# A change to a kernel

A Trainium2 kernel in Tile. Each change is traced through the code before it is run; then its result is given, and at the end why.

## The inputs

From the reference program:

~~~python
D_MODEL = 2048
BATCH = 1
SEQ = 256
DEPTH = 1
CHUNK = 64
Q_BLOCK = 128
D_PLE = 256
EPS = 1e-6
POOL_WIDTH = D_MODEL // 2
POOL_WINDOWS = (2, 4, 8, 16)
POOL_GROUPS = len(POOL_WINDOWS)
POOL_GROUP_WIDTH = POOL_WIDTH // POOL_GROUPS
V_HEAD = 128
MLA_HEADS = (D_MODEL // 2) // V_HEAD
MLA_WIDTH = MLA_HEADS * V_HEAD
QK_NOPE = 128
QK_ROPE = 64
QK_HEAD = QK_NOPE + QK_ROPE
Q_LORA = 512
KV_LORA = 512
ROPE_THETA = 10000.0
MIX_WIDTH = POOL_WIDTH + MLA_WIDTH
IN_COLS = POOL_WIDTH + Q_LORA + KV_LORA + QK_ROPE
PEER_HEADS = 8
PEER_NKEYS = 128
PEER_EXPERTS = PEER_NKEYS * PEER_NKEYS
PEER_DKEY = 256
PEER_HALF = PEER_DKEY // 2
PEER_TOPK = 16
PEER_TOK_BLOCK = 128
N_ATT_HEADS = 8
HEAD_DIM = 128
ATT_WIDTH = N_ATT_HEADS * HEAD_DIM
MOBA_BLOCK = 256
MOBA_TOPK = 3
Q_CHUNK = 128
N_SGU_GROUPS = 8
SGU_GROUP_DIM = 128
SGU_WIDTH = N_SGU_GROUPS * SGU_GROUP_DIM
SGU_CHUNK = 128
IN_WIDTH = 4 * ATT_WIDTH + 3 * SGU_WIDTH + 2 * D_MODEL
NEG_INF = -1e30
def setup_inputs(seed=0):
    out = dict(first_inputs(seed))
    for name, value in second_inputs(seed + 1).items():
        if name != "x":
            out[name + "_2"] = value
    return out
def setup_inputs(seed=0):
    import zlib
    import numpy as np
    out = dict(_drawn_inputs(seed))
    spreads = {}
    factors = {'mix_norm_gain': 3.028,
     'q_lat_gain': 8.0,
     'kv_lat_gain': 6.671,
     'q_norm_gain': 8.0,
     'k_norm_gain': 7.377,
     'ple_norm_gain': 193.078,
     'norm_g_2': 8.0,
     'q_norm_g_2': 34.932,
     'k_norm_g_2': 90.876,
     'sgu_norm_g_2': 24.292,
     'b_spatial_2': 9.861,
     'ffn_norm_gain': 4.114}
    for name, (base, spread) in spreads.items():
        noise = np.random.default_rng([zlib.crc32(name.encode()), seed]).standard_normal(out[name].shape)
        drawn = base * np.exp(spread * noise) if base else spread * noise
        out[name] = __import__('jax').numpy.asarray(drawn.astype(out[name].dtype))
    for name, factor in factors.items():
        out[name] = (out[name] * factor).astype(out[name].dtype)
    return out
~~~

## The kernel

This version passes the check below. Parts that the changes do not touch are left out, as marked.

~~~python
# ... lines 1 to 4 stand in the diff
import concourse.tile as tile
from concourse import mybir
from concourse._compat import with_exitstack
from concourse.masks import make_identity
F32 = mybir.dt.float32
F32R = mybir.dt.float32r
BF16 = mybir.dt.bfloat16
I32 = mybir.dt.int32
U32 = mybir.dt.uint32
AF = mybir.ActivationFunctionType
OP = mybir.AluOpType
AX = mybir.AxisListType.X
EPS = 1e-6
GC1 = math.sqrt(2.0 / math.pi)
GC3 = GC1 * 0.044715
NEG = -3.0e38
# ... lines 21 to 28 stand in the diff
    def add(self, g):
        self.gens.append(g)
    def one(self):
        if not self.gens:
            return 0.0
        try:
            c = next(self.gens[0])
            return 1.0 if c is None else c
        except StopIteration:
            self.gens.pop(0)
            return 0.0
    def run(self, budget):
        self.credit = min(self.credit, 0.0) + budget
        while self.credit > 0 and self.gens:
            self.credit -= self.one()
    def drain(self):
        while self.gens:
            self.one()
        self.credit = 0.0
class Stream:
    def __init__(self):
        self.steps, self.ip, self.im = [], 0, 0
    def prep(self):
        while self.ip < len(self.steps) and self.ip <= self.im + self.steps[self.ip].la:
            if sum(s.nw for s in self.steps[self.im:self.ip + 1]) > WB:
                break
            self.steps[self.ip].prep()
            self.ip += 1
    def adv(self, n, bg=None, budget=1.0):
        for _ in range(n):
            self.prep()
            self.steps[self.im].mm()
            self.im += 1
            if bg is not None:
                bg.run(budget)
def pipelined(stages, n, cost):
    for i in range(n + len(stages) - 1):
# ... lines 66 to 68 left out
        yield cost
@with_exitstack
def tile_kernel(ctx: ExitStack, tc: tile.TileContext, A, out, dbg=None):
    nc = tc.nc
    V, S, T, G, SP = nc.vector, nc.scalar, nc.tensor, nc.gpsimd, nc.sync
    PS = bass.MemoryType.PSUM
    dbg = dbg or {}
    const = ctx.enter_context(tc.tile_pool(name="const", bufs=1))
    wp = ctx.enter_context(tc.tile_pool(name="wp", bufs=1))
    xp = ctx.enter_context(tc.tile_pool(name="xp", bufs=1))
    psp = ctx.enter_context(tc.tile_pool(name="psp", bufs=4, space=PS))
    ctx.enter_context(tc.manual_schedule())
    def raw_tile():
        return wp.tile([128, 2048], F32, tag="raw", name="raw", bufs=3)
    def wh_tile():
        return wp.tile([128, 1024], F32R, tag="wh", name="wh", bufs=WB)
    def wl_tile():
        return wp.tile([128, 1024], F32R, tag="wl", name="wl", bufs=WB)
    def bank(tag):
        return psp.tile([128, 512], F32, tag=tag, name=tag)
# ... lines 89 to 91 left out
    def split(hi, lo, src):
        S.activation(hi, src, AF.Copy)
        V.tensor_tensor(lo, src, hi.bitcast(F32), op=OP.subtract)
    def split_scaled(parts):
        for hi, lo, src, col in parts:
            S.activation(hi, src, AF.Copy, scale=col)
        for hi, lo, src, col in parts:
# ... lines 99 to 103 left out
        V.tensor_scalar(m, ssq, inv, EPS, op0=OP.mult, op1=OP.add)
        V.tensor_scalar(ti, m.bitcast(I32), 1, None, op0=OP.logical_shift_right)
        V.tensor_scalar(y.bitcast(I32), ti, -1.0, 1597463007.0, op0=OP.mult, op1=OP.add)
        yield 0.5
        for _ in range(3):
# ... lines 109 to 113 left out
    ident = const.tile([128, 128], F32, name="ident")
# ... lines 115 to 123 left out
    pt = bank("ms")
# ... lines 125 to 128 left out
    def gains_dma():
# ... lines 130 to 142 left out
        ):
            dst = g2t[r0:r0 + n, :]
# ... lines 145 to 153 left out
        pt = bank("ms")
# ... lines 155 to 160 left out
        return bass.AP(tensor=ap.tensor, offset=ap.offset, ap=[[0, 128], [1, n]])
    junk = const.tile([128, 512], BF16, name="junk")
    strm = Stream()
    bg = Background()
    class GStep:
        def __init__(self, g, k):
            self.g, self.k = g, k
            self.la = 3
            self.nw = 2 if g.ncols > 1024 else 1
        def prep(self):
            g, k = self.g, self.k
            if k % g.kper == 0:
                n = min(g.kper, g.nk - k)
                raw = raw_tile()[:, :n * g.ncols].rearrange("p (k c) -> p k c", k=n)
                if g.blocked:
                    r0 = k // 8 * 1024
                    src = g.W[r0:r0 + 1024].rearrange("(q b i) c -> q i b c", q=4, b=8)
                    for q in range(4):
                        SP.dma_start(raw[32 * q:32 * q + 32],
                                     src[q][:, k % 8:k % 8 + n, g.col0:g.col0 + g.ncols])
                else:
                    src = g.W[(g.k0 + k) * 128:(g.k0 + k + n) * 128, g.col0:g.col0 + g.ncols]
                    SP.dma_start(raw, src.rearrange("(k p) c -> p k c", p=128))
                g.raw = raw
            raw = g.raw[:, k % g.kper, :]
            self.w = []
            cut = g.chunks[0][1] if self.nw == 2 else g.ncols
            for b0, b1 in ((0, cut), (cut, g.ncols))[:self.nw]:
                hi, lo = wh_tile()[:, :b1 - b0], wl_tile()[:, :b1 - b0]
                split(hi, lo, raw[:, b0:b1])
                self.w += [(hi[:, c0 - b0:c0 - b0 + sz], lo[:, c0 - b0:c0 - b0 + sz]) for c0, sz in g.chunks
                           if b0 <= c0 < b1]
        def mm(self):
            g, k = self.g, self.k
            if k == 0:
                g.acc = [[bank(g.tags[c]) for c in range(len(g.chunks))] for tb in range(2)]
            first, last = k == 0, k == g.nk - 1
            for tb in range(2):
                xh, xl = g.lhs(k, tb)
                for c, (c0, sz) in enumerate(g.chunks):
                    hi, lo = self.w[c]
                    o = g.acc[tb][c][:, :sz]
                    T.matmul(o, xh, hi, start=first, stop=False)
                    T.matmul(o, xh, lo, start=False, stop=False)
                    T.matmul(o, xl, hi, start=False, stop=last)
            if last:
                for tb in range(2):
                    for c, (c0, sz) in enumerate(g.chunks):
                        g.evac(tb, c0, sz, g.acc[tb][c][:, :sz])
                if g.after:
                    g.after()
    class Group:
        pass
    C1024 = [(0, 512), (512, 512)]
    def gemm(W, nk, col0, chunks, lhs, evac, k0=0, kper=2, tags=("acc", "acc", "ms"), after=None, blocked=False):
        g = Group()
        g.W, g.nk, g.col0, g.chunks, g.lhs, g.evac, g.k0, g.kper, g.tags, g.after, g.blocked = (
            W, nk, col0, chunks, lhs, evac, k0, kper, tags, after, blocked)
        g.ncols = sum(s for _, s in chunks)
        for k in range(nk):
            strm.steps.append(GStep(g, k))
    xt = {}
    def new_xt():
        xt["h"] = xp.tile([128, 16, 256], F32R, tag="xh", name="xh")
        xt["l"] = xp.tile([128, 16, 256], F32R, tag="xl", name="xl")
    def lhs_pair(hi, lo):
        return lambda k, tb: (hi()[:, k, tb * 128:(tb + 1) * 128], lo()[:, k, tb * 128:(tb + 1) * 128])
    lhs_x = lhs_pair(lambda: xt["h"], lambda: xt["l"])
    home = {}
    def transposed(src, col, hi, lo, j, n=2, blocked=False):
        pt = bank("ms")
# ... lines 232 to 249 left out
    def flat(t):
        return t.rearrange("p a b -> p (a b)")
# ... lines 252 to 261 left out
    pending = {n: [] for n in ssp}
    def squares_gen(name, after=None):
# ... lines 264 to 302 left out
    def ev_h(base, ss=None):
# ... lines 304 to 341 left out
    strm.ip = 1
# ... lines 343 to 345 left out
    X = {}
    def setup_pool():
# ... lines 348 to 356 left out
        for g, w in enumerate((2, 4, 8, 16)):
# ... lines 358 to 360 left out
            for c0, c1 in ((0, 256), (256, 384)):
                b = band[:, g, c0:c1]
                G.affine_select(b, b, pattern=[[1, c1 - c0]], compare_op=OP.is_ge, fill=0.0, base=0,
                                channel_multiplier=-1)
                G.affine_select(b, b, pattern=[[-1, c1 - c0]], compare_op=OP.is_ge, fill=0.0, base=w - 1,
                                channel_multiplier=1)
# ... lines 367 to 371 left out
        for tb in range(2):
# ... lines 373 to 423 left out
    bg.drain()
# ... lines 425 to 435 left out
        for tb in range(2):
# ... lines 437 to 441 left out
    for _ in range(16):
# ... lines 443 to 445 left out
    bg.drain()
# ... lines 447 to 478 left out
        for tb in range(2):
# ... lines 480 to 487 left out
        V.tensor_tensor(dst, x, cb, op=OP.mult)
        V.tensor_tensor(tmp, x, sb, op=OP.mult)
# ... lines 490 to 492 left out
        pt = bank("ms")
# ... lines 494 to 498 left out
        pt = bank("ms")
# ... lines 500 to 513 left out
        for tb in range(2):
# ... lines 515 to 532 left out
        for tb in range(2):
# ... lines 534 to 536 left out
        for tb in range(2):
# ... lines 538 to 540 left out
        for tb in range(2):
# ... lines 542 to 562 left out
    def probs_T(pool, s0, s1):
        pt = bank("ms")
# ... lines 565 to 568 left out
        S.activation(pT, pt[:, 0:384], AF.Copy)
        return pT
    odone = [0]
    def att_gen():
        rq, kv = rqk["rq"], L["kv"]
        sv, nv, pv = {}, {}, {}
        def scores(hd):
            r, i = 64 * (hd % 2), hd // 2
            ps = bank("ms")
            for tb in range(2):
                n = 128 * (tb + 1)
                o = ps[:, tb * 256:tb * 256 + n]
# ... lines 581 to 583 left out
            sv[hd] = [mx.tile([128, 256], F32, tag=f"s{tb}", name=f"s{tb}", bufs=3) for tb in range(2)]
            nv[hd] = [softmax(mx, sv[hd][tb], ps[:, tb * 256:tb * 256 + 128 * (tb + 1)], rq[:, tb, hd:hd + 1], mask1,
# ... lines 586 to 591 left out
        def outs(hd):
            po = bank("ms")
            T.matmul(po[:, 0:256], kv[:, 0, hd, 128:256], pv[hd][:, 0:256], start=True, stop=False)
            T.matmul(po[:, 128:256], kv[:, 1, hd, 128:256], pv[hd][:, 256:384], start=False, stop=True)
            split(ot["h"][:, hd, :], ot["l"][:, hd, :], po[:, 0:256])
            odone[0] = hd + 1
        yield from pipelined((scores, exps, probs, outs), 8, 1.9)
    strm.adv(8, setup, 1.2)
    setup.drain()
# ... lines 601 to 604 left out
    L["wpool"] = raw_tile().rearrange("p (g k c) -> p g k c", g=4, k=2)
    SP.dma_start(L["wpool"], A["w_pool"][0].rearrange("g (k p) c -> p g k c", p=128))
    strm.adv(4, bg, 1.0)
    strm.prep()
    for _ in pool_gen():
        bg.one()
    bg.drain()
# ... lines 612 to 615 left out
    for k in range(8):
        while odone[0] <= k:
            bg.one()
        strm.adv(1, bg, 1.5)
    bg.drain()
    dump("oth", ot["h"].bitcast(F32))
    strm.adv(2)
    new_xt()
    bg.add(xt_gen("ffn", 0, 4))
    bg.add(squares_gen("ffn"))
    strm.adv(6, bg, 1.1)
    bg.drain()
    bg.add(xt_gen("ffn", 4, 8))
# ... lines 629 to 634 stand in the diff
    p2 = ExitStack()
    tk = p2.enter_context(tc.tile_pool(name="tk", bufs=1))
# ... lines 637 to 648 stand in the diff
    def g2(shape, dt=F32, name="g2"):
        return tk.tile(shape, dt, tag="g2", name=name, bufs=5)
    iota = tk.tile([128, 16], F32, name="iota")
    G.iota(iota, pattern=[[1, 16]], base=0, channel_multiplier=0, allow_small_or_imprecise_dtypes=True)
    r_bc = tk.tile([128, 256], F32, name="r_bc")
    iotaf = tk.tile([128, 128], F32, name="iotaf")
    G.iota(iotaf, pattern=[[1, 128]], base=0, channel_multiplier=0, allow_small_or_imprecise_dtypes=True)
    eT = tk.tile([128, 2, 256], F32, name="eT")
    gT = tk.tile([128, 256], F32, name="gT")
    vsel2 = [tk.tile([128, 8, 16], F32, name=f"vsel{s}") for s in range(2)]
    i122 = [[tk.tile([128, 8, 16], F32, name=f"i{s}{b}") for s in range(2)] for b in range(2)]
# ... lines 660 to 665 stand in the diff
        def __init__(self, f):
            self.f = f
            self.nf = NF if f < NFU else 0
            self.nw = 1 if self.nf == 8 else 2
            self.la = 1
            self.uT = None
            steps[f] = self
        def load(self):
            e = self.f * 128
            raw = raw_tile().rearrange("p (g c) -> p g c", g=4)
            src = A["expert_u"][0, e:e + 128, :].rearrange("(g j) (s q c) -> s q j g c", g=4, s=2, q=4)
            for i in range(8):
                s, q = i // 4, i % 4
                SP.dma_start(raw[32 * q:32 * q + 32, :, 256 * s:256 * s + 256], src[s, q])
            self.raw = raw
        def turn(self):
            self.load()
            uT = big.tile([128, 16, 4, 32], F32, tag="uT", name="uT", bufs=2)
            V.transpose(uT.rearrange("p b g j -> p g b j"), self.raw.rearrange("p g (b i) -> p g b i", i=32))
            self.uT = uT.rearrange("p b g j -> p (b g j)")
        def prep(self):
            if self.uT is None:
                self.turn()
            n = (16 - self.nf) * 128 // self.nw
            self.u = []
            for i in range(self.nw):
                hi, lo = wh_tile()[:, :n], wl_tile()[:, :n]
                S.activation(hi, self.uT[:, self.nf * 128 + i * n:self.nf * 128 + (i + 1) * n], AF.Copy)
                self.u.append((hi, lo))
            if self.f + 1 < NE:
                steps[self.f + 1].turn()
            for i, (hi, lo) in enumerate(self.u):
# ... lines 698 to 704 stand in the diff
            for k in range(self.nf, 16):
                hi, lo = self.u[(k - self.nf) // per]
                c = slice((k - self.nf) % per * 128, ((k - self.nf) % per + 1) * 128)
                T.matmul(acc, hi[:, c], xt["h"][:, k, :], start=(k == 0), stop=False)
                T.matmul(acc, hi[:, c], xt["l"][:, k, :], start=False, stop=False)
                T.matmul(acc, lo[:, c], xt["h"][:, k, :], start=False, stop=(k == 15))
            u_finish()
            a = t1(F32, "ga")
            S.activation(a, acc, AF.Square)
            V.scalar_tensor_tensor(a, a, GC1 / GC3, acc, op0=OP.add, op1=OP.mult)
            pend.append((self.f, acc, a))
    pend = []
    def u_finish():
        if not pend:
            return
# ... lines 720 to 776 stand in the diff
        S.dma_start(sk[:, 8:16], A["sub_k2"][0].rearrange("h n d -> n h d"))
        yield
        pt = bank("ms")
        for tb in range(2):
            T.transpose(pt[:, tb * 128:(tb + 1) * 128], rr["ffn"][:, tb:tb + 1].to_broadcast([128, 128]), ident)
        V.tensor_copy(r_bc, pt[:, 0:256])
        yield
        yield
        yield
        for j in range(4):
            pt = bank("ms")
            for i in range(4):
                T.transpose(pt[:, i * 128:(i + 1) * 128], sk[:, 4 * j + i, :], ident)
            S.activation(skT[:, 4 * j:4 * j + 4, :].rearrange("p a b -> p (a b)"), pt, AF.Copy)
            yield
    def p_gen():
        pin = g2([128, 2, 256], name="pin")
        S.dma_start(pin, A["p"][0, 0].rearrange("(b p) c -> p b c", p=128))
        PP["h"] = g2([128, 2, 256], F32R, "pph")
        PP["l"] = g2([128, 2, 256], F32R, "ppl")
        yield 3.0
        pt = bank("ms")
        for kk in range(2):
            for tb in range(2):
                T.transpose(pt[:, kk * 256 + tb * 128:kk * 256 + (tb + 1) * 128],
                            pin[:, tb, kk * 128:(kk + 1) * 128], ident)
        split(flat(PP["h"]), flat(PP["l"]), pt)
        yield
    def scores_gen(grp):
        for h2 in range(2):
            qT = []
            for i in range(2):
                hd = 2 * h2 + i
                pt = bank("ms")
                for side in range(2):
                    for tb in range(2):
                        c0 = hd * 256 + side * 128
                        T.transpose(pt[:, side * 256 + tb * 128:side * 256 + (tb + 1) * 128],
                                    pq2[grp][:, tb, c0:c0 + 128], ident)
                t = g2([128, 2, 256], name="qT")
                S.activation(t.rearrange("p a b -> p (a b)"), pt, AF.Copy)
                qT.append(t)
                yield 0.5
            for tb in range(2):
                ps = bank("ms")
                for i in range(2):
                    for side in range(2):
# ... lines 824 to 833 stand in the diff
        V.max_index(idx[:, 0:8], vals[:, 0:8], src)
        V.match_replace(tmp, vals[:, 0:8], src, NEG)
        V.max(vals[:, 8:16], tmp)
        V.max_index(idx[:, 8:16], vals[:, 8:16], tmp)
    def topk_pair(tb, h0, s):
        vsel, i12, csel = vsel2[tb], i122[tb], csel2[tb]
        for i in range(2):
            hd = h0 + i
            v12 = tk.tile([128, 2, 16], F32, tag="v12", name="v12", bufs=2)
            ix = tk.tile([128, 2, 16], U32, tag="ix", name="ix", bufs=2)
            for side in range(2):
                top16(v12[:, side], ix[:, side], s[:, 2 * i + side, :], 128)
                S.activation(i12[side][:, hd, :], ix[:, side], AF.Copy)
                yield 1.05
            cand = g2([128, 16, 16], name="cand")
            V.tensor_tensor(cand, v12[:, 0][:, :, None].to_broadcast([128, 16, 16]),
                            v12[:, 1][:, None, :].to_broadcast([128, 16, 16]), op=OP.add)
            top16(vsel[:, hd], csel[:, hd], cand.rearrange("p a b -> p (a b)"), 256)
            yield 2.1
# ... lines 853 to 860 stand in the diff
            else:
                V.tensor_scalar(rc, ci, 15, None, op0=OP.bitwise_and)
            V.tensor_copy(rf.rearrange("p a b -> p (a b)"), rc)
            for h2 in range(4):
                oh = g2([128, 2, 16, 16], name="oh")
                hs = slice(2 * h2, 2 * h2 + 2)
                V.tensor_tensor(oh, rf[:, hs][:, :, :, None].to_broadcast([128, 2, 16, 16]),
                                iota[:, None, None, :].to_broadcast([128, 2, 16, 16]), op=OP.is_equal)
                V.tensor_tensor(oh, oh, i12[side][:, hs][:, :, None, :].to_broadcast([128, 2, 16, 16]), op=OP.mult)
                V.tensor_reduce(esel[side][:, 32 * h2:32 * h2 + 32].rearrange("p (a b) -> p a b", a=2), oh, AX, OP.add)
                yield 1.9
        g3 = gsel.rearrange("p (a b) -> p a b", a=8)
        V.tensor_tensor(g3, vsel, vsel[:, :, 0:1].to_broadcast([128, 8, 16]), op=OP.subtract)
        S.activation(gsel, gsel, AF.Exp)
        sm = tk.tile([128, 8], F32, tag="sm", name="sm", bufs=2)
        V.tensor_reduce(sm, g3, AX, OP.add)
        V.reciprocal(sm, sm)
        V.scalar_tensor_tensor(g3, g3, 0.5, sm[:, :, None].to_broadcast([128, 8, 16]), op0=OP.mult, op1=OP.mult)
        yield 4.0
        pt = bank("ms")
        for i, src in enumerate((esel[0], esel[1], gsel)):
            T.transpose(pt[:, i * 128:(i + 1) * 128], src, ident)
        tt = slice(tb * 128, (tb + 1) * 128)
        S.activation(eT[:, 0, tt], pt[:, 0:128], AF.Copy)
        S.activation(eT[:, 1, tt], pt[:, 128:256], AF.Copy, scale=-1.0)
        S.activation(gT[:, tt], pt[:, 256:384], AF.Copy)
        dump(f"e1_{tb}", esel[0])
        dump(f"e2_{tb}", esel[1])
        dump(f"g_{tb}", gsel)
        yield
    def gate_gen(t0, cost):
        def one_hots(b):
            o1 = tk.tile([128, 4, 128], F32, tag="o1", name="o1", bufs=3)
            o2 = tk.tile([128, 4, 128], F32, tag="o2", name="o2", bufs=3)
            for j in range(4):
                t = 4 * b + j
                S.activation(o2[:, j], iotaf, AF.Square, bias=eT[:, 1, t:t + 1])
# ... lines 898 to 924 stand in the diff
            V.tensor_tensor(x[k], xt["h"][:, k, :].bitcast(F32), xt["l"][:, k, :].bitcast(F32), op=OP.add)
            V.tensor_tensor(x[k], x[k], r_bc, op=OP.mult)
        def parts(k):
            split(xt["h"][:, k, :], xt["l"][:, k, :], x.pop(k))
        x = {}
        yield from pipelined((scaled, parts), 16, 1.0)
    strm.adv(2)
    for _ in range(4):
        bg.one()
        strm.adv(1)
    bg.drain()
    bg.add(sk_gen())
    xs = Background()
    xs.add(xs_gen())
    for k in range(6, 16):
        bg.one()
        if k >= 8:
            xs.one()
            if k == 15:
                xs.one()
        strm.adv(1)
    bg.drain()
# ... lines 947 to 969 stand in the diff
            S.activation(t, ps, AF.Tanh, scale=rhalf[:, tb:tb + 1])
            c = base + c0
            gated.append((t, pp[:, tb, c:c + sz], h[:, tb, c:c + sz]))
            pending["n2"].append((tb, c))
        return f
    gated = []
    def add_gated():
        for t, proj, d in gated:
            V.scalar_tensor_tensor(t, t, 1.0, proj, op0=OP.add, op1=OP.mult)
# ... lines 979 to 987 stand in the diff
    def t8(dt=F32):
        return b8.tile([128, 2048], dt, tag="b8", name="b8", bufs=9)
    B = {}
    def nat(n):
        return B[n].rearrange("p (b c) -> p b c", b=2)
    def get(n, tb):
        return B[n].rearrange("p (b h d) -> p b h d", b=2, d=128)[:, tb]
    def ev_plain(n):
        def f(tb, c0, sz, ps):
            if n not in B:
                B[n] = t8()
            S.activation(nat(n)[:, tb, c0:c0 + sz], ps, AF.Copy, scale=r2[:, tb:tb + 1])
        return f
    def ev_tanh(n):
        def f(tb, c0, sz, ps):
            if n not in B:
                B[n] = t8()
            S.activation(nat(n)[:, tb, c0:c0 + sz], ps, AF.Tanh, scale=r2h[:, tb:tb + 1])
        return f
    def gelu_gen(n):
        for tb in range(2):
            for c in range(2):
                x = nat(n)[:, tb, c * 512:(c + 1) * 512]
                a = b8.tile([128, 512], F32, tag="ga2", name="ga2", bufs=3)
# ... lines 1012 to 1018 left out
    def silu_gen(n):
        for tb in range(2):
            for c in range(2):
                x = nat(n)[:, tb, c * 512:(c + 1) * 512]
                a = b8.tile([128, 512], F32, tag="ga2", name="ga2", bufs=3)
# ... lines 1024 to 1026 left out
    def head_ss(n):
        for tb in range(2):
            for c in range(2):
                a = b8.tile([128, 512], F32, tag="ga2", name="ga2", bufs=3)
                S.activation(a, nat(n)[:, tb, c * 512:(c + 1) * 512], AF.Square)
                V.tensor_reduce(ss8[:, tb, 4 * c:4 * c + 4], a.rearrange("p (h d) -> p h d", d=128), AX, OP.add)
    def qstat_gen():
        head_ss("q")
        yield
        yield from rms_gen(flat(rq2), flat(ss8), 16, 1.0 / 128)
        V.tensor_scalar(flat(rq2), flat(rq2), 128 ** -0.5, None, op0=OP.mult)
        yield
    def kstat_gen():
        head_ss("k")
        yield
        yield from rms_gen(flat(rk2), flat(ss8), 16, 1.0 / 128)
        for tb in range(2):
            V.tensor_tensor(get("k", tb), get("k", tb), rk2[:, tb][:, :, None].to_broadcast([128, 8, 128]), op=OP.mult)
            yield
    def ws_gen():
# ... lines 1047 to 1052 left out
        for j in range(2):
# ... lines 1054 to 1058 left out
            G.affine_select(d, d, pattern=[[0, 4], [1, 128]], compare_op=OP.is_ge, fill=0.0, base=0,
                            channel_multiplier=-1)
            yield
    def att2_gen():
        B["att"] = t8()
        for hd in range(8):
# ... lines 1065 to 1072 left out
            ps = bank("ms")
# ... lines 1074 to 1093 left out
    TT = {}
    def to_T(n, src, scale):
        TT[n + "h"], TT[n + "l"] = t8(F32R), t8(F32R)
        hi, lo = (TT[n + x].rearrange("p (k t) -> p k t", k=8) for x in "hl")
# ... lines 1098 to 1110 left out
        for tb in range(2):
# ... lines 1112 to 1120 left out
        V.tensor_scalar(flat(rv2), flat(rv2), 0.5, None, op0=OP.mult)
        yield
        for tb in range(2):
# ... lines 1124 to 1127 left out
    def sgu_gen():
        for tb in range(2):
            for g4 in range(2):
                pt = bank("ms")
# ... lines 1132 to 1139 left out
                c = slice(g4 * 512, (g4 + 1) * 512)
# ... lines 1141 to 1143 left out
        yield from to_T("b", "ub", 0.25)
    def on(*gens):
        def f():
            for g in gens:
                bg.add(g())
        return f
    W2 = A["w_in_2"][0]
    for n, i, ev, after in (
        ("q", 0, ev_plain, on(qstat_gen)),
        ("k", 1, ev_plain, on(kstat_gen)),
        ("v", 2, ev_plain, on(att2_gen)),
        ("za", 3, ev_plain, on(lambda: silu_gen("za"))),
        ("vb", 5, ev_plain, on(lambda: gelu_gen("vb"), vnorm_gen, ya_gen)),
# ... lines 1157 to 1162 left out
    ):
        gemm(W2, 16, 1024 * i, C1024, lhs_x, ev(n), after=after)
    def ev_ya(i):
        def f(tb, c0, sz, ps):
            d = nat(f"ga{i}")[:, tb, c0:c0 + sz]
            V.scalar_tensor_tensor(d, d, 1.0, ps, op0=OP.add, op1=OP.mult)
        return f
    def ev_yb(i):
        def f(tb, c0, sz, ps):
            d = nat(f"gb{i}")[:, tb, c0:c0 + sz]
            a = nat(f"ga{i}")[:, tb, c0:c0 + sz]
            V.scalar_tensor_tensor(d, d, 1.0, ps, op0=OP.add, op1=OP.mult)
            V.tensor_tensor(a, a, d, op=OP.add)
        return f
    def pair_T(n):
        return lhs_pair(lambda: TT[n + "h"].rearrange("p (k t) -> p k t", k=8),
                        lambda: TT[n + "l"].rearrange("p (k t) -> p k t", k=8))
    for i in range(2):
        gemm(A["w_proj_a_2"][0], 8, 1024 * i, C1024, pair_T("a"), ev_ya(i))
        gemm(A["w_proj_b_2"][0], 8, 1024 * i, C1024, pair_T("b"), ev_yb(i), tags=("ms", "ms"))
    def ev_out(base):
        def f(tb, c0, sz, ps):
            d = h[:, tb, base + c0:base + c0 + sz]
            V.scalar_tensor_tensor(d, ps, 0.5, d, op0=OP.mult, op1=OP.add)
            SP.dma_start(out[0, tb * 128:(tb + 1) * 128, base + c0:base + c0 + sz], d)
# ... lines 1188 to 1199 stand in the diff
    strm.adv(1)
    bg.one()
    strm.adv(1)
    bg.add(squares_gen("ple", lambda: V.tensor_scalar(rhalf, rr["ple"], 0.5, None, op0=OP.mult)))
    strm.adv(15, bg)
    bg.drain()
    strm.adv(1)
    bg.add(xt_gen("n2", 0, 4))
    strm.adv(1)
    for j in range(4):
        strm.adv(2)
        bg.one()
    bg.add(squares_gen("n2"))
    strm.adv(6, bg)
    bg.drain()
    strm.adv(1)
    bg.add(xt_gen("n2", 4, 8))
    p2.close()
# ... lines 1218 to 1221 left out
    b8 = p3.enter_context(tc.tile_pool(name="b8", bufs=1))
# ... lines 1223 to 1227 left out
    G.memset(mask2, 0.0)
    G.affine_select(mask2[:, 128:256], mask2[:, 128:256], pattern=[[-1, 128]], compare_op=OP.is_ge, fill=-1e30,
                    base=0, channel_multiplier=1)
# ... lines 1231 to 1233 left out
    for j in range(4):
        bg.one()
        strm.adv(1)
    bg.drain()
# ... lines 1238 to 1240 left out
    bg.drain()
    if "att" in dbg:
        dump("q2", nat("ga0"))
    def merged_gen(i, j0, j1):
        for j in range(j0, j1):
            pt = bank("ms")
            for kk in range(2):
                for tb in range(2):
                    k = 2 * j + kk
                    T.transpose(pt[:, kk * 256 + tb * 128:kk * 256 + (tb + 1) * 128],
                                nat(f"ga{i}")[:, tb, k * 128:(k + 1) * 128], ident)
            k0 = 8 * i + 2 * j
            split(flat(xt["h"][:, k0:k0 + 2, :]), flat(xt["l"][:, k0:k0 + 2, :]), pt)
# ... lines 1254 to 1259 left out
    bg.drain()
# ... lines 1261 to 1264 left out
    bg.drain()
# ... lines 1266 to 1286 left out
~~~

## The check

Each version is built for the chip and then run in the instruction-level simulator with its race detector on. The run must end, and the outputs must be finite and agree with the reference within bounds. A version can fail by a data race, a semaphore race, a deadlock, NaN or inf, wrong values, a read of memory that it has not written, or a refusal by the build. The simulator fills memory that was never written with NaN and refuses most reads of bytes that still belong to an earlier tile. Tile gives a tile its slot at its first write; tiles of one tag take their slots in the order in which the code first writes them, while other ready work may be reordered; a deadlock over slots is found when the kernel is built. The race detector takes semaphore waits and drains, with what follows from them, as order. Queue order serves between TensorE's matmuls and transposes, except in the row-tile case below; on another engine it does not order a compute instruction's write after an earlier compute instruction's read, whatever the distance. It also counts as data races, when nothing orders them, two engines on one PSUM bank and 32-partition quadrant, reads included; two matmuls from different row tiles of one tiling mode into one bank and quadrant; and two Pool instructions in which different Q7 cores both read or both write the same 16 partitions, the cores being counted from each operand's start partition. A wait on an engine's compute instruction covers its earlier compute instructions. Most reads of SBUF or PSUM bytes last written under another tensor's name are refused, padding included.

## Change 1, to the kernel above

~~~diff
--- before.py
+++ after.py
@@ -1,4 +1,5 @@
 import math
+from itertools import islice
 from contextlib import ExitStack
 import numpy as np
 import concourse.bass as bass
@@ -21,8 +22,8 @@
 NE = 128
 WB = 4
 NF = 8
-NFU = 48
-BUD = 2.3
+NFU = 84
+WA, WB0, WB1 = 82, 27, 111
 class Background:
     def __init__(self):
         self.gens, self.credit = [], 0.0
@@ -629,6 +630,9 @@
     bg.add(squares_gen("ffn", nothing))
     p1.close()
     dump("h1", h)
+    dr = ctx.enter_context(tc.tile_pool(name="dr", bufs=1, space=bass.MemoryType.DRAM))
+    hD = dr.tile([128, 2, 2048], F32, name="hD")
+    SP.dma_start(hD, h)
     if "stop1" in dbg:
         bg.drain()
         return
@@ -637,12 +641,10 @@
     home["gath"] = tk
     big = p2.enter_context(tc.tile_pool(name="big", bufs=1))
     GB = big.tile([128, NE, 64], F32, name="GB")
-    pq2 = [GB[:, 32 * i:32 * i + 32, :].rearrange("p a b -> p (a b)").rearrange("p (b c) -> p b c", b=2)
-           for i in range(2)]
+    pq2 = [h[:, :, 1024 * i:1024 * i + 1024] for i in range(2)]
     skT = GB[:, 64:96, :].rearrange("p a b -> p (a b)").rearrange("p (s n) -> p s n", s=16)
-    dr = p2.enter_context(tc.tile_pool(name="dr", bufs=1, space=bass.MemoryType.DRAM))
-    actD = dr.tile([NE, 128, 256], F32, name="actD")
-    gD = dr.tile([4, 128, NE * 64], F32, name="gD")
+    AG = dr.tile([NE * 128, 512], F32, name="AG")
+    listD = dr.tile([NE * 128, 1], F32, name="listD")
     xf = big.tile([128, NF, 256], F32, name="xf")
     def t1(dt, name):
         return tk.tile([128, 256], dt, tag="t1", name=name, bufs=5)
@@ -660,6 +662,17 @@
     csel2 = [tk.tile([128, 8, 16], U32, name=f"csel{s}") for s in range(2)]
     esel = [tk.tile([128, 128], F32, name=f"e{s}") for s in range(2)]
     gsel = tk.tile([128, 128], F32, name="gsel")
+    pcol = tk.tile([128, 1], F32, name="pcol")
+    G.iota(pcol, pattern=[[0, 1]], base=0, channel_multiplier=1, allow_small_or_imprecise_dtypes=True)
+    idf = tk.tile([128, 128], F32, name="idf")
+    G.iota(idf, pattern=[[128, 128]], base=0, channel_multiplier=1, allow_small_or_imprecise_dtypes=True)
+    posU = tk.tile([128, 128], U32, name="posU")
+    listI = tk.tile([128, 128], U32, name="listI")
+    flag = tk.tile([1, 4], F32, name="flag")
+    flagI = tk.tile([1, 1], I32, name="flagI")
+    gap = tk.tile([1, 1], F32, name="gap")
+    ubank = [bank("acc") for _ in range(3)]
+    cnt = bank("acc")
     PP = {}
     steps = {}
     class UStep:
@@ -698,7 +711,7 @@
                 V.tensor_tensor(lo, self.uT[:, self.nf * 128 + i * n:self.nf * 128 + (i + 1) * n], hi.bitcast(F32),
                                 op=OP.subtract)
         def mm(self):
-            acc = bank("acc")[:, 0:256]
+            acc = ubank[self.f % 3][:, 0:256]
             for k in range(self.nf):
                 T.matmul(acc, self.uT[:, k * 128:(k + 1) * 128], xf[:, k, :], start=(k == 0), stop=False)
             per = (16 - self.nf) // self.nw
@@ -720,57 +733,63 @@
         f, x, a = pend.pop()
         S.activation(a, a, AF.Tanh, scale=GC3)
         V.scalar_tensor_tensor(a, a, 1.0, x, op0=OP.add, op1=OP.mult)
-        G.dma_start(actD[f], a)
+        G.dma_start(AG[f * 128:f * 128 + 128, 0:256], a)
     class VStep:
         la = 1
         nw = 2
         acc = None
-        def __init__(self, f):
-            self.f = f
+        def __init__(self, b, tbs, first, last, rest=None):
+            self.b, self.tbs, self.first, self.last, self.rest = b, tbs, first, last, rest
+        @staticmethod
+        def tiles():
+            ag = tk.tile([128, 512], F32, tag="o1", name="ag", bufs=3)
+            return ag, raw_tile()[:, 0:2048], t1(F32R, "ph"), t1(F32R, "pl")
         def prep(self):
-            f = self.f
-            raw = raw_tile()[:, 0:2048]
-            SP.dma_start(raw, A["expert_v"][0, f * 128:f * 128 + 128, :])
-            a = t1(F32, "va")
-            SP.dma_start(a, actD[f])
-            i = f // 4 % 3
-            g = GB[:, 16 * i:16 * i + 16, :].rearrange("p a b -> p (a b)").rearrange("p (g c) -> p g c", g=4)
-            if f % 4 == 0:
-                SP.dma_start(g, gD[:, :, 64 * f:64 * f + 256].rearrange("g e c -> e g c"))
-            c = 64 * (f % 4)
-            a3 = a.rearrange("p (g c) -> p g c", g=4)
-            V.tensor_tensor(a3, a3, g[:, :, c:c + 64], op=OP.mult)
-            ph = t1(F32R, "ph")
-            pl = t1(F32R, "pl")
-            split(ph, pl, a)
+            idx = bass.IndirectOffsetOnAxis(ap=listI[:, self.b:self.b + 1], axis=0)
+            if self.rest:
+                ag, raw, ph, pl = self.rest
+            else:
+                ag, raw, ph, pl = self.tiles()
+            G.indirect_dma_start(out=ag, out_offset=None, in_=AG[:, :], in_offset=idx)
+            G.indirect_dma_start(out=raw, out_offset=None, in_=A["expert_v"][0], in_offset=idx)
+            c = slice(128 * self.tbs[0], 128 * self.tbs[-1] + 128)
+            V.tensor_tensor(ag[:, c], ag[:, c], ag[:, 256 + c.start:256 + c.stop], op=OP.mult)
+            split(ph[:, c], pl[:, c], ag[:, c])
             self.p = (ph, pl)
             self.w = []
             for c in range(2):
-                hi, lo = wh_tile()[:, :1024], wl_tile()[:, :1024]
+                if self.rest:
+                    hi, lo = [xt[n].rearrange("p k t -> p (k t)")[:, c * 1024:(c + 1) * 1024] for n in "hl"]
+                else:
+                    hi, lo = wh_tile()[:, :1024], wl_tile()[:, :1024]
                 split(hi, lo, raw[:, c * 1024:(c + 1) * 1024])
                 self.w += [(hi[:, i * 512:(i + 1) * 512], lo[:, i * 512:(i + 1) * 512]) for i in range(2)]
         def mm(self):
-            first, last = self.f == 0, self.f == NE - 1
-            if first:
+            if VStep.acc is None:
                 VStep.acc = [[bank("acc" if tb == 0 else "ms") for c in range(4)] for tb in range(2)]
             ph, pl = self.p
-            for tb in range(2):
+            for tb in self.tbs:
                 t = slice(tb * 128, (tb + 1) * 128)
+                first, last = tb in self.first, tb in self.last
                 for c in range(4):
                     o = VStep.acc[tb][c]
                     T.matmul(o, ph[:, t], self.w[c][0], start=first, stop=False)
                     T.matmul(o, ph[:, t], self.w[c][1], start=False, stop=False)
                     T.matmul(o, pl[:, t], self.w[c][0], start=False, stop=last)
-            if last:
-                for tb in range(2):
-                    for c in range(4):
-                        d = h[:, tb, c * 512:(c + 1) * 512]
-                        V.tensor_tensor(d, VStep.acc[tb][c], d, op=OP.add)
-                        pending["ple"].append((tb, c * 512))
+    def v_order():
+        both = list(range(WB0, WA))
+        one = [x for ab in zip(range(WB0), range(WA, WA + WB0)) for x in ab] + list(range(WA + WB0, WB1))
+        out, nb, no = [], 0, 0
+        while nb < len(both) or no < len(one):
+            if no >= len(one) or nb * len(one) <= no * len(both) and nb < len(both):
+                out.append((both[nb], (0, 1)))
+                nb += 1
+            else:
+                out.append((one[no], (0,) if one[no] < WA else (1,)))
+                no += 1
+        return out
     for f in range(NE):
         strm.steps.append(UStep(f))
-    for f in range(NE):
-        strm.steps.append(VStep(f))
     def sk_gen():
         sk = raw_tile().rearrange("p (a b) -> p a b", a=16)
         S.dma_start(sk[:, 0:8], A["sub_k1"][0].rearrange("h n d -> n h d"))
@@ -824,10 +843,12 @@
                         T.matmul(ps[:, (2 * i + side) * 128:(2 * i + side + 1) * 128],
                                  qT[i][:, side, tb * 128:(tb + 1) * 128],
                                  skT[:, side * 8 + 4 * grp + 2 * h2 + i, :], start=True, stop=True)
-                s = g2([128, 4, 128], name="sc")
-                S.activation(s.rearrange("p a b -> p (a b)"), ps, AF.Copy)
+                S.activation(pq2[grp][:, tb, h2 * 512:h2 * 512 + 512], ps, AF.Copy)
                 yield 0.5
-                yield from topk_pair(tb, 4 * grp + 2 * h2, s)
+    def pairs_gen(tb, grp):
+        for h2 in range(2):
+            s = pq2[grp][:, tb, h2 * 512:h2 * 512 + 512].rearrange("p (a b) -> p a b", a=4)
+            yield from topk_pair(tb, 4 * grp + 2 * h2, s)
     def top16(vals, idx, src, n):
         tmp = g2([128, 256], name="mr")[:, :n]
         V.max(vals[:, 0:8], src)
@@ -853,8 +874,8 @@
     def topk_gen(tb):
         vsel, i12, csel = vsel2[tb], i122[tb], csel2[tb]
         ci = csel.rearrange("p a b -> p (a b)")
-        rc = tk.tile([128, 128], U32, tag="rc", name="rc", bufs=2)
-        rf = tk.tile([128, 8, 16], F32, tag="rf", name="rf", bufs=2)
+        rc = tk.tile([128, 128], U32, tag="rc", name="rc", bufs=1)
+        rf = tk.tile([128, 8, 16], F32, tag="rf", name="rf", bufs=1)
         for side in range(2):
             if side == 0:
                 V.tensor_scalar(rc, ci, 4, None, op0=OP.logical_shift_right)
@@ -898,27 +919,110 @@
                 V.tensor_scalar(o1[:, j], iotaf, eT[:, 0, t:t + 1], gT[:, t:t + 1], op0=OP.is_equal, op1=OP.mult)
             S.activation(flat(o2), flat(o2), AF.Relu, scale=-1.0, bias=1.0)
             return o1, o2
-        def products(oh):
+        def products(b, oh):
             acc = bank("ms")
             o1, o2 = oh
             for j in range(4):
                 T.matmul(acc[:, j * 128:(j + 1) * 128], o2[:, j], o1[:, j], start=True, stop=True)
+            for j in range(4):
+                t = (4 * b + j) % 128
+                T.matmul(cnt[:, 128 * tb:128 * tb + 128], o2[:, j].bitcast(BF16)[:, 1::2], o1[:, j].bitcast(BF16)[:, 1::2],
+                         start=(t == 0), stop=(t == 127))
             return acc
         def place(b, acc):
             S.activation(GB[:, :, 4 * b:4 * b + 4], acc.rearrange("p (t f) -> p f t", t=4), AF.Copy)
-        b0 = t0 // 4
+        tb, b0 = t0 // 128, t0 // 4
         ohs = []
         for i in range(2):
             ohs.append(one_hots(b0 + i))
             yield cost
         for b in range(16):
-            acc = products(ohs.pop(0))
+            acc = products(b0 + b, ohs.pop(0))
             if b < 14:
                 ohs.append(one_hots(b0 + b + 2))
             yield cost
             place(b, acc)
-        S.dma_start(gD[t0 // 64], flat(GB))
-        yield 4.0
+    def store_gen(t0, cost):
+        dst = AG.rearrange("(f e) c -> e f c", e=128)
+        for i in range(16):
+            S.dma_start(dst[:, 8 * i:8 * i + 8, 256 + t0:320 + t0], GB[:, 8 * i:8 * i + 8, :])
+            yield cost
+    def lists_gen():
+        wt = g2([128, 1024], BF16, "wt")
+        V.memset(wt[:, 0:384], 0.0)
+        V.memset(wt[:, 512:896], 1.0)
+        V.tensor_scalar(wt[:, 384:512], iotaf, pcol, None, op0=OP.is_gt)
+        ab = t1(BF16, "ab")
+        V.tensor_scalar(ab, cnt[:, 0:256], 0.0, None, op0=OP.is_gt)
+        a, b = ab[:, 0:128], ab[:, 128:256]
+        cls = g2([128, 4, 128], BF16, "cls")
+        V.tensor_tensor(cls[:, 1], a, b, op=OP.mult)
+        V.tensor_tensor(cls[:, 0], a, cls[:, 1], op=OP.subtract)
+        V.tensor_tensor(cls[:, 2], b, cls[:, 1], op=OP.subtract)
+        V.tensor_tensor(cls[:, 3], a, cls[:, 2], op=OP.add)
+        V.tensor_scalar(cls[:, 3], cls[:, 3], -1.0, 1.0, op0=OP.mult, op1=OP.add)
+        pt = bank("ms")
+        for c in range(4):
+            T.matmul(pt[:, c:c + 1], cls[:, c], wt[:, 512:513], start=True, stop=True)
+        tot = t1(BF16, "tot")
+        V.tensor_copy(tot[:, 0:4], pt[:, 0:4])
+        ps = bank("ms")
+        T.matmul(ps, wt[:, 384:512], cls.rearrange("p a b -> p (a b)"), start=True, stop=False)
+        for c in range(4):
+            T.matmul(ps, tot[:, c:c + 1].to_broadcast([128, 128]), wt[:, 384 - 128 * c:896 - 128 * c],
+                     start=False, stop=(c == 3))
+        q = g2([128, 4, 128], name="q")
+        V.tensor_tensor(q, cls, ps.rearrange("p (a b) -> p a b", a=4), op=OP.mult)
+        pf = t1(F32, "pf")
+        V.tensor_reduce(pf[:, 0:128], q.rearrange("p a b -> p b a"), AX, OP.add)
+        V.tensor_copy(posU, pf[:, 0:128])
+        V.tensor_scalar(flag[:, 0:1], ps[0:1, 128:129], float(WB0 * 128), None, op0=OP.is_lt)
+        V.tensor_scalar(flag[:, 1:2], ps[0:1, 256:257], float(WA * 128), None, op0=OP.is_gt)
+        V.tensor_scalar(flag[:, 2:3], ps[0:1, 384:385], float(WB1 * 128), None, op0=OP.is_gt)
+        V.tensor_tensor(flag[:, 0:1], flag[:, 0:1], flag[:, 1:2], op=OP.add)
+        V.tensor_tensor(flagI, flag[:, 0:1], flag[:, 2:3], op=OP.add)
+        yield 3.0
+        for f in range(NE):
+            i = G.indirect_dma_start(out=listD[:, :], out_offset=bass.IndirectOffsetOnAxis(ap=posU[:, f:f + 1], axis=0),
+                                     in_=idf[:, f:f + 1], in_offset=None)
+            tc.declare_no_dep(i.ins, group="list", reason="the rows written are all different")
+            tc.add_to_no_dep_group("list", i.ins)
+            G.memset(gap, 0.0)
+            if f % 6 == 5:
+                yield 1.0
+        lt = t1(F32, "lt")
+        SP.dma_start(lt[:, 0:128], listD.rearrange("(b p) o -> b (p o)", p=128))
+        yield
+        pt = bank("ms")
+        T.transpose(pt[:, 0:128], lt[:, 0:128], ident)
+        V.tensor_copy(listI, pt[:, 0:128])
+        yield
+    def both_gen(a, b, na, nb):
+        a, b = iter(a), iter(b)
+        live = True
+        while live:
+            live = False
+            for it, n in ((a, na), (b, nb)):
+                for _ in range(n):
+                    c = next(it, None)
+                    if c is not None:
+                        live = True
+                        yield c
+    def chain(*gens):
+        for g in gens:
+            yield from g
+    def peer_gen():
+        yield from chain(pairs_gen(0, 0), scores_gen(1), pairs_gen(0, 1), topk_gen(0))
+        rest = chain(pairs_gen(1, 0), pairs_gen(1, 1), topk_gen(1))
+        yield from gate_gen(0, 1.2)
+        yield from both_gen(store_gen(0, 0.1), islice(rest, 14), 1, 1)
+        yield from gate_gen(64, 1.2)
+        yield from both_gen(store_gen(64, 0.1), rest, 1, 2)
+        yield from gate_gen(128, 1.2)
+        yield from store_gen(128, 0.6)
+        yield from gate_gen(192, 1.2)
+        yield from both_gen(store_gen(192, 0.1), lists_gen(), 1, 2)
+        yield from p_gen()
     def xs_gen():
         def scaled(k):
             x[k] = xf[:, k, :] if k < NF else t1(F32, "xs")
@@ -947,23 +1051,28 @@
     bg.add(scores_gen(0))
     for k in range(8):
         xs.one()
-        strm.adv(1, bg, 0.5)
-    strm.adv(8, bg, 1.3)
-    bg.add(scores_gen(1))
-    bg.add(topk_gen(0))
-    bg.add(topk_gen(1))
-    strm.adv(NFU, bg, BUD)
-    for t0 in range(0, 256, 64):
-        bg.add(gate_gen(t0, 0.9))
-    bg.add(p_gen())
-    strm.adv(NE - NFU, bg, 1.15)
+        strm.adv(1, bg, 0.7)
     bg.drain()
+    bg.add(peer_gen())
+    strm.adv(8, bg, 2.0)
+    strm.adv(NFU, bg, 2.2)
+    strm.adv(NE - NFU, bg, 2.0)
     u_finish()
-    pp = None
+    bg.drain()
+    pp = GB[:, 0:64, :].rearrange("p a b -> p (a b)").rearrange("p (b c) -> p b c", b=2)
     def ev_pp(base):
         def f(tb, c0, sz, ps):
             S.activation(pp[:, tb, base + c0:base + c0 + sz], ps, AF.Copy, scale=0.5)
         return f
+    lhs_pp = lhs_pair(lambda: PP["h"], lambda: PP["l"])
+    gemm(A["w_ple_proj"][0], 2, 0, C1024, lhs_pp, ev_pp(0), tags=("ms", "ms"))
+    vs = v_order()
+    seen = [[i for i, (b, tbs) in enumerate(vs) if tb in tbs] for tb in range(2)]
+    for i, (b, tbs) in enumerate(vs):
+        strm.steps.append(VStep(b, tbs, [tb for tb in range(2) if seen[tb][0] == i],
+                                [tb for tb in range(2) if seen[tb][-1] == i]))
+    NV = len(vs)
+    gemm(A["w_ple_proj"][0], 2, 1024, C1024, lhs_pp, ev_pp(1024))
     def ev_gate(base):
         def f(tb, c0, sz, ps):
             t = g2([128, 512], name="gt")
@@ -979,9 +1088,6 @@
             V.tensor_tensor(d, d, t, op=OP.add)
         gated.clear()
     rhalf = small("rhalf", 2)
-    lhs_pp = lhs_pair(lambda: PP["h"], lambda: PP["l"])
-    for i in range(2):
-        gemm(A["w_ple_proj"][0], 2, 1024 * i, C1024, lhs_pp, ev_pp(1024 * i))
     for i in range(2):
         gemm(A["w_ple_gate"][0], 16, 1024 * i, C1024, lhs_x, ev_gate(1024 * i), after=add_gated)
     r2 = rr["n2"]
@@ -1188,12 +1294,24 @@
         return f
     for i in range(2):
         gemm(A["w_out_2"][0], 16, 1024 * i, C1024, lhs_x, ev_out(1024 * i), tags=(("acc", "ms")[i],) * 2)
-    strm.adv(NE)
+    SP.dma_start(h, hD)
+    strm.adv(2 + NV)
+    rest = (tk.tile([128, 512], F32, tag="o1", name="ag", bufs=3),
+            big.tile([128, 2048], F32, tag="uT", name="rest", bufs=2), t1(F32R, "ph"), t1(F32R, "pl"))
+    with tc.If(nc.values_load(flagI[0:1, 0:1], min_val=0, max_val=3) > 0):
+        for tb, blocks in ((0, list(range(WA, NE))), (1, list(range(WB0)) + list(range(WB1, NE)))):
+            for b in blocks:
+                v = VStep(b, (tb,), [], [tb], rest)
+                v.prep()
+                v.mm()
+    for tb in range(2):
+        for c in range(4):
+            d = h[:, tb, c * 512:(c + 1) * 512]
+            V.tensor_tensor(d, VStep.acc[tb][c], d, op=OP.add)
+            pending["ple"].append((tb, c * 512))
     dump("h2", h)
     if "stop2" in dbg:
         return
-    pp = GB[:, 0:64, :].rearrange("p a b -> p (a b)").rearrange("p (b c) -> p b c", b=2)
-    strm.adv(2)
     new_xt()
     bg.add(xt_gen("ple", 0, 8))
     bg.one()
~~~

### Trace

1. Hunks in order.
- Imports: `islice`. Constants: `NFU = 84`, `WA, WB0, WB1 = 82, 27, 111`; `BUD` goes.
- `dr` moves to `ctx`; `h` is saved to `hD`.
- `pq2` now aliases `h`; `actD` and `gD` become `AG` [16384, 512] and `listD`.
- New `tk` tiles `pcol`, `idf`, `posU`, `listI`, `flag`, `flagI`, `gap`; `ubank` (3 banks) and `cnt` (1 bank), all tag "acc".
- `UStep.mm` writes `ubank[f % 3]`; `u_finish` stores to `AG[.., 0:256]`.
- `VStep` gathers `AG` and `expert_v` rows by `listI`; `v_order` is new; evacuation moves out of `mm`.
- Scores are written back into `pq2`; `pairs_gen` is split off; `rc`, `rf` get `bufs=1`.
- `products` adds bf16 matmuls into `cnt`; `store_gen`, `lists_gen`, `peer_gen` are new.
- Schedule: new budgets, `pp` defined earlier, first `w_ple_proj` gemm on "ms" before the V steps, second on "acc" after them.
- Tail: `h` restored, `strm.adv(2 + NV)`, `rest` tiles, `tc.If` fallback, evacuation, `strm.adv(2)` removed.

2. Do the "acc" slots suffice? The tag has 4 slots. The two `pq` gemms take 4 "acc" tiles each. `ubank[0]` is first written at U step 0, after both gemms' evacuations are traced. `ubank[0..2]` plus `cnt` make 4. `u_finish()` in step f reads the bank of f−1; step f+2 rewrites it, a same-tile dependency. `VStep.acc[0]` needs all 4 slots: last reads are the final `u_finish()` and `ab = cnt > 0`, both traced before `strm.adv(2 + NV)`. `VStep.acc[1]` on "ms" follows the first `w_ple_proj` gemm, evacuated in its own `mm`. No slot cycle.

3. Does the order of `peer_gen` have its inputs? Its first 8 steps at budget 2.0 give credit 16 while gemm 2 of `pq` runs k = 8..15. `pairs_gen(0, 0)` costs 2 × 2 × (1.05 + 1.05 + 2.1) = 16.8. So `scores_gen(1)` starts only once credit passes about 16, which is after `mm` of k = 15 has traced the evacuation into `pq2[1]`. At the seventh step credit totals 14 < 14.7, the start of the last yield, so the generator is still in group 0.

4. Do in-place scores destroy unread `pq`? For `h2`, the transposes read columns `hd * 256 + side * 128` with hd = 2·h2, 2·h2+1, that is `h2*512 .. h2*512+512`, both `tb`. The scores overwrite exactly that range, after the `qT` copies. `h2 = 1` columns stay intact. `h` itself is saved by `SP.dma_start(hD, h)` and restored before the evacuation. The `squares_gen("ffn", nothing)` body is left out; its `bg.drain()` precedes the first evacuation into `pq2[0]` at k = 15.

5. `skT` is `GB[:, 64:96]` and `place` writes `GB[:, :, 4b:4b+4]` over it. `scores_gen(1)`, the last reader, is in the first chain, before `gate_gen(0)`. `store_gen(t0)` is exhausted before the next `gate_gen` places. All yields in these generators carry numbers, so `c is not None` ends nothing early; the bare final yield of `topk_gen(1)` comes after its `eT`/`gT` writes. `gate_gen(128)` therefore finds `eT[:, :, 128:256]` written.

6. `cnt` accumulation: do two groups clash in one bank? The Trainium skill, PSUM page, states that a starting matmul clears the written-bits of the whole bank but not data. Group tb = 0 runs t = 0..127 over `gate_gen(0)` and `gate_gen(64)`, columns 0:128. Group tb = 1 starts at `(4*32 + 0) % 128 = 0` only after it, columns 128:256. Columns 0:128 are then only read. The operands `[:, 1::2]` are the high halves of fp32, [128, 128] bf16, 2-byte aligned. Gates are positive, so `cnt > 0` marks used experts; a gate that underflows contributes nothing.

7. Positions. `cnt[e, f]`, `idf[p, f] = 128 f + p`, equals the `AG` row `(f e)`. `wt[k, 384 + m] = (m > k)`, zeros left of it, ones from 512 to 896. First matmul: exclusive prefix over partitions per column. For class c the slice `wt[:, 384-128c : 896-128c]` gives zeros for blocks below c, the triangle for block c, ones above; columns 896:1024 are never read. `tot` ≤ 128 is exact in bf16. So `pf` is a permutation of 0..16383, exact in fp32, and every `listD` row is written once. `ps[0, 128]`, `[0, 256]`, `[0, 384]` are the class ends n0, n0+n1, n0+n1+n2.

8. Block coverage. tb = 0 runs blocks 0..81, tb = 1 runs 27..110; NV = 55 + 27 + 27 + 2 = 111. Each token block makes 128 × 128 draws over 16384 experts; uniform use gives about 63 %: n0 ≈ 30 blocks, n0+n1 ≈ 81, three classes ≈ 111. The limits are tight, so the `If` may be taken. The fallback adds 82..127 for tb = 0 and 0..26, 111..127 for tb = 1, disjoint from the main pass; unneeded blocks have zero gates. Its matmuls have `start=False` onto banks whose bits are set, and `stop` has no effect on hardware per the same PSUM page. How Tile treats accumulation after `stop` is not printed.

9. The scatter loop: 128 indirect DMAs into `listD[:, :]` with dependencies among them removed. Rows are disjoint by step 7, so no byte has two writers. The read `SP.dma_start(lt..., listD...)` is not in the group and depends on the writers. The Trainium skill, DMA page, warns that completions are not ordered among DMAs and that a shared semaphore can be met by a later DMA's increments. With no dependency among the scatters, their semaphore use is Tile's; `G.memset(gap, 0.0)` between them is a one-partition write of one tile, ordered as a write after write. This is the open risk; the printed lines show no faulty wait.

10. When is `listI` first read? `prep` looks ahead: after the last U step come two `GStep`s (`la = 3`, `nw = 1`, 1024 columns). The last `prep()` inside `strm.adv(NE - NFU)` finds no further steps, because the gemm and V steps are appended only after `bg.drain()`. So `listI`, `PP` and all `AG` columns (0:256 by `u_finish`, 256:512 by four `store_gen`) are traced before the first gather.

11. Tags. "o1": `ag` is 2 KiB, the tag's size, 3 slots, at most 2 live plus `rest`. "t1", 5 slots: `ph`, `pl` of two steps are 4. After the last V step, lookahead preps `GStep`s that use raw, wh, wl only. "g2", 5 slots: `wt`, `cls`, `q` die before `pin`, `pph`, `ppl`. `rest` tiles are first written inside the `If` with their tags otherwise free. The fallback writes `xt["h"]`, `xt["l"]` as F32R after the U steps, before `new_xt()`. `rc`, `rf` at one slot: `topk_gen(0)` ends before `topk_gen(1)` begins.

12. Step count at the tail. Formerly `adv(2)` + 2 steps covered 4 projection steps; now 2 steps run before the V steps and the second gemm's 2 steps follow `new_xt()`. Its "acc" banks wait on the evacuation, already traced. `pp` in `GB[:, 0:64]` is written after the last `store_gen` read. SBUF growth is about 1.5 KiB less 1 KiB from `rc`, `rf`.

13. No fault is certain from the printed lines. The riskiest new access is the read of `listD` after the unordered scatters; it is closed by the permutation `V.tensor_copy(posU, pf[:, 0:128])` and by the read staying outside the group. Possible but unshown: a semaphore race among the scatters, then a build refusal at the `If`. The forecast is a pass.

Verdict before the run: it passes the check (chance of passing: 60 in 100).

### Result

The version passed the check.

## Why change 1 passed

A near version deadlocked:

~~~text
DeadlockException: Deadlock detected!
Tile ph_18060 (needed by I-18050, BassTileConditionalBlock from kernel.py::1298) is waiting for a slot of tag 't1' of pool 'tk' (bufs=5); only 2 of that tag's slots are held (by ph_18000, pl_18001), but this control-flow block can't start until as many are free as its body uses.
If the tiles on a line above must be live at the same time, raise bufs= for their tag or give some of them another tag.
  line 1399, in kernel: with tile.TileContext(nc) as tc:
~~~

From that version to this one:

~~~diff
--- before.py
+++ after.py
@@ -739,19 +739,20 @@
         nw = 2
         acc = None
-        def __init__(self, b, tbs, first, last, rest=False):
+        def __init__(self, b, tbs, first, last, rest=None):
             self.b, self.tbs, self.first, self.last, self.rest = b, tbs, first, last, rest
+        @staticmethod
+        def tiles():
+            ag = tk.tile([128, 512], F32, tag="o1", name="ag", bufs=3)
+            return ag, raw_tile()[:, 0:2048], t1(F32R, "ph"), t1(F32R, "pl")
         def prep(self):
             idx = bass.IndirectOffsetOnAxis(ap=listI[:, self.b:self.b + 1], axis=0)
-            ag = tk.tile([128, 512], F32, tag="o1", name="ag", bufs=3)
+            if self.rest:
+                ag, raw, ph, pl = self.rest
+            else:
+                ag, raw, ph, pl = self.tiles()
             G.indirect_dma_start(out=ag, out_offset=None, in_=AG[:, :], in_offset=idx)
-            if self.rest:
-                raw = big.tile([128, 2048], F32, tag="uT", name="rest", bufs=2)
-            else:
-                raw = raw_tile()[:, 0:2048]
             G.indirect_dma_start(out=raw, out_offset=None, in_=A["expert_v"][0], in_offset=idx)
             c = slice(128 * self.tbs[0], 128 * self.tbs[-1] + 128)
             V.tensor_tensor(ag[:, c], ag[:, c], ag[:, 256 + c.start:256 + c.stop], op=OP.mult)
-            ph = t1(F32R, "ph")
-            pl = t1(F32R, "pl")
             split(ph[:, c], pl[:, c], ag[:, c])
             self.p = (ph, pl)
@@ -1295,9 +1296,11 @@
         gemm(A["w_out_2"][0], 16, 1024 * i, C1024, lhs_x, ev_out(1024 * i), tags=(("acc", "ms")[i],) * 2)
     SP.dma_start(h, hD)
-    strm.adv(1 + NV)
+    strm.adv(2 + NV)
+    rest = (tk.tile([128, 512], F32, tag="o1", name="ag", bufs=3),
+            big.tile([128, 2048], F32, tag="uT", name="rest", bufs=2), t1(F32R, "ph"), t1(F32R, "pl"))
     with tc.If(nc.values_load(flagI[0:1, 0:1], min_val=0, max_val=3) > 0):
         for tb, blocks in ((0, list(range(WA, NE))), (1, list(range(WB0)) + list(range(WB1, NE)))):
             for b in blocks:
-                v = VStep(b, (tb,), [], [tb], True)
+                v = VStep(b, (tb,), [], [tb], rest)
                 v.prep()
                 v.mm()
@@ -1310,5 +1313,4 @@
     if "stop2" in dbg:
         return
-    strm.adv(1)
     new_xt()
     bg.add(xt_gen("ple", 0, 8))
~~~

The weak point is the `tc.If` fallback. The deciding rule comes from the message: this control-flow block can't start until as many slots of tag `t1` are free as its body uses.

In the near version `prep` called `t1(F32R, "ph")` and `t1(F32R, "pl")` inside the block. That happened in each of 46 + 27 + 17 = 90 fallback steps, on a tag with `bufs=5`.

`strm.adv(1 + NV)` also stopped one step short of 2 projection steps plus `NV` V steps. Lookahead (`la = 1`, `nw` 2 + 2 ≤ `WB`) had already prepared the last `VStep`, whose `mm` came only at the `strm.adv(1)` after the block. `ph_18000` and `pl_18001` are that step's tiles: before the block only `VStep.prep` makes tiles of these names, and only this step still had its `mm` to come. They are released only after the block, while the block waits for their slots, and 3 free slots were too few for I-18050.

This version closes both sides. `strm.adv(2 + NV)` traces every reader of those tiles before the `If`. `rest = (...)` creates `ag`, `rest`, `ph` and `pl` once outside the block, and `ag, raw, ph, pl = self.rest` reuses them, so the body makes no new tile and takes only two `t1` slots, at the first writes of `ph` and `pl` inside it. Either edit alone: not run. The kernel before the change had no such block. The pass settles nothing about the chip.

The trace in hindsight. The forecast was right. Steps 11 and 12 carried it by counting `2 + NV` and placing `rest`. They did not state the block's slot rule, and step 13 ranked the `listD` read as the riskiest access instead.

Step 5 is false at "All yields in these generators carry numbers": `lists_gen` ends with two bare yields, its 23rd and 24th. Both fall in round 12 of `both_gen`, within the 16 rounds of `store_gen`, so `listI` is still written.

Step 4 rested on the left-out `squares_gen` body, and steps 8 and 9 on unprinted Tile behaviour. The result settles the build of the `If` and shows no scatter race in the simulator. Whether the fallback branch executed is not shown.

To carry over. When a change adds a `tc.If` whose body uses pool tiles, count per tag the slots the body would allocate. Then check whether a tile prepared by lookahead before the block is last read after it.
